# A change to a kernel

A Trainium2 kernel in raw Bass. Each change is traced through the code before it is run; then its result is given, and at the end why.

## The inputs

From the reference program:

~~~python
D_MODEL = 1024
BATCH = 1
SEQ = 256
DEPTH = 2
N_MIXERS = 3
Q_BLOCK = 128
ROPE_THETA = 500000.0
EPS = 1e-6
MAX_POS_OFFSET = 4096
SB_HEADS = 8
SB_HEAD_DIM = D_MODEL // SB_HEADS
MLA_HEADS = 8
MLA_Q_LORA = 256
MLA_KV_LORA = 128
MLA_NOPE_DIM = 128
MLA_ROPE_DIM = 64
MLA_V_DIM = D_MODEL // MLA_HEADS
DSA_HEADS = 8
DSA_KV_HEADS = 2
DSA_HEAD_DIM = 128
DSA_ROT_DIM = DSA_HEAD_DIM // 4
IDX_HEADS = 8
IDX_DIM = 64
IDX_ROT_DIM = IDX_DIM // 4
DSA_TOPK_MAX = 256
DSA_IN_WIDTH = (DSA_HEADS * DSA_HEAD_DIM + 2 * DSA_KV_HEADS * DSA_HEAD_DIM
                + IDX_HEADS * IDX_DIM + IDX_DIM + IDX_HEADS)
D_FF = 2816
N_EXPERTS = 8
TOP_K = 2
D_FF_EXPERT = 1408
kernel_name = 'hybrid_sb_mla_dsa_moe_adaln'
_drawn_inputs = setup_inputs
def setup_inputs(seed: int = 0) -> dict:
    key = jax.random.key(seed)
    keys = iter(jax.random.split(key, 40))
    def nrm(shape, scale):
        return jax.random.normal(next(keys), shape, jnp.float32) * scale
    def gain(shape):
        return 1.0 + nrm(shape, 0.02)
    d = D_MODEL
    n_a, n_b, n_c = _n_layers_of(N_MIXERS, 0), _n_layers_of(N_MIXERS, 1), _n_layers_of(N_MIXERS, 2)
    n_dense, n_moe = _n_layers_of(2, 0), _n_layers_of(2, 1)
    x = nrm((BATCH, SEQ, d), 1.0)
    c = nrm((BATCH, d), 1.0)
    offset = jax.random.randint(next(keys), (BATCH, 1), 0, MAX_POS_OFFSET, dtype=jnp.int32)
    positions = offset + jnp.arange(SEQ, dtype=jnp.int32)[None, :]
    return {
        'x': x,
        'c': c,
        'positions': positions,
        'ada_w': nrm((DEPTH, d, 6 * d), 0.5 * d ** -0.5),
        'ada_b': nrm((DEPTH, 6 * d), 0.02),
        'norm_g': gain((DEPTH, 4, d)),
        'sb_w_in': nrm((n_a, d, 3 * SB_HEADS * SB_HEAD_DIM), d ** -0.5),
        'sb_w_out': nrm((n_a, SB_HEADS * SB_HEAD_DIM, d), (SB_HEADS * SB_HEAD_DIM) ** -0.5),
        'mla_w_in': nrm((n_b, d, MLA_Q_LORA + MLA_KV_LORA + MLA_ROPE_DIM), d ** -0.5),
        'mla_g_q': gain((n_b, MLA_Q_LORA)),
        'mla_w_q_up': nrm((n_b, MLA_Q_LORA, MLA_HEADS * (MLA_NOPE_DIM + MLA_ROPE_DIM)), MLA_Q_LORA ** -0.5),
        'mla_g_kv': gain((n_b, MLA_KV_LORA)),
        'mla_w_kv_up': nrm((n_b, MLA_KV_LORA, MLA_HEADS * (MLA_NOPE_DIM + MLA_V_DIM)), MLA_KV_LORA ** -0.5),
        'mla_w_out': nrm((n_b, MLA_HEADS * MLA_V_DIM, d), (MLA_HEADS * MLA_V_DIM) ** -0.5),
        'dsa_w_in': nrm((n_c, d, DSA_IN_WIDTH), d ** -0.5),
        'dsa_g_kidx': gain((n_c, IDX_DIM)),
        'dsa_w_out': nrm((n_c, DSA_HEADS * DSA_HEAD_DIM, d), (DSA_HEADS * DSA_HEAD_DIM) ** -0.5),
        'ffn_w_gu': nrm((n_dense, d, 2 * D_FF), d ** -0.5),
        'ffn_w_down': nrm((n_dense, D_FF, d), D_FF ** -0.5),
        'moe_w_router': nrm((n_moe, d, N_EXPERTS), d ** -0.5),
        'moe_b_router': nrm((n_moe, N_EXPERTS), 0.01),
        'moe_w_gu': nrm((n_moe, N_EXPERTS, d, 2 * D_FF_EXPERT), d ** -0.5),
        'moe_w_down': nrm((n_moe, N_EXPERTS, D_FF_EXPERT, d), D_FF_EXPERT ** -0.5),
    }
def setup_inputs(seed=0):
    import zlib
    import numpy as np
    out = dict(_drawn_inputs(seed))
    spreads = {}
    factors = {'mla_g_q': 5.632, 'mla_g_kv': 3.383, 'moe_b_router': 3.139}
    for name, (base, spread) in spreads.items():
        noise = np.random.default_rng([zlib.crc32(name.encode()), seed]).standard_normal(out[name].shape)
        drawn = base * np.exp(spread * noise) if base else spread * noise
        out[name] = __import__('jax').numpy.asarray(drawn.astype(out[name].dtype))
    for name, factor in factors.items():
        out[name] = (out[name] * factor).astype(out[name].dtype)
    return out
~~~

## The kernel

This version passes the check below. Parts that the changes do not touch are left out, as marked.

~~~python
from contextlib import ExitStack
import concourse.bass as bass
from concourse import mybir
F32 = mybir.dt.float32
F32R = mybir.dt.float32r
I32 = mybir.dt.int32
ALU = mybir.AluOpType
ACT = mybir.ActivationFunctionType
AX = mybir.AxisListType
P = 128
T = 256
TC = T // P
D = 1024
DC = D // P
EPS = 1e-6
SB_H = 8
FF = 2816
FG = FF // 256
FC = FF // P
MLA_H = 8
QL, KVL, NOPE, ROPE = 256, 128, 128, 64
HR = ROPE // 2
MLA_IN = QL + KVL + ROPE
QW = NOPE + ROPE
KVW = 2 * P
E = 8
EF = 1408
EFC = EF // P
EW = (4, 4, 3)
EG = len(EW)
ED = (EFC + 1) // 2
VISITS = 2 * E
CAP = P
R = 6
PIECE = 2048
NEG = -1.0e30
MAGIC = 12582912.0
TWO_PI = 6.283185307179586
PI_A, PI_B = 6.28125, 0.0019350051879882812
PI_C = TWO_PI - PI_A - PI_B
PI_MAX = 3.1415925
COND_ROW = 20
NROWS = 21
def trunk(nc, x_d, c_d, pos_d, ada_w, ada_b, norm_g, sb_w_in, sb_w_out, mla_w_in, mla_g_q, mla_w_q_up,
# ... lines 45 to 49 left out
    def add_ada(layer, third, k):
        stream.append(("ada", (layer, third, k), ada_w[layer][k * P:(k + 1) * P, third * 2048:third * 2048 + 2048],
                       (2048,)))
    def add_weight(name, src, shape):
        first.setdefault(name, len(weight_no))
        weight_no[len(stream)] = len(weight_no)
        stream.append(("weight", name, src, shape))
# ... lines 57 to 90 left out
    NG = 4 * EG
    NK = NG + ED
# ... lines 93 to 96 left out
    def expert_piece(e, k):
        if k < NG:
            j, q = divmod(k, 4)
            return moe_w_gu[e, q, :, 4 * f0[j] * P:4 * (f0[j] * P + gw[j])], (2, 2, gw[j])
        d = k - NG
        return moe_w_down[e, :, 2 * d * D:(2 * d + dk[d]) * D], (dk[d], D)
    def piece_elems(shape):
        n = 1
        for s in shape:
            n *= s
        return n
    ctx = ExitStack()
    with ctx:
        cursor = [(nc.sbuf_base + 63) // 32 * 32]
        def sb(name, shape, dt=F32, at=None):
            if at is None:
                at = cursor[0]
                cursor[0] += (4 * piece_elems(shape[1:]) + 31) // 32 * 32
            return nc.alloc_sbuf_tensor_at(name, shape, dt, offset=at)
# ... lines 116 to 130 left out
        before = sb("before", [P, P])
# ... lines 132 to 171 left out
        count_f = sb("count_f", [P, 1])
        slot_no = sb("slot_no", [P, P])
        from_last = sb("from_last", [P, 1])
        last_slot = sb("slot_in_last", [P, 2, TC])
        in_last = sb("in_last", [P, 2, TC])
        wt_last = sb("wt_last", [P, TC])
        n_last = sb("n_last", [P, 1], I32)
        acc_at = cursor[0]
        acc = sb("acc", [P, 6 * D])
        base = cursor[0]
        t32 = sb("t32", [P, DC, T], at=base + 36864)
        junk = sb("junk", [P, D], at=base)
        v0 = sb("v0", [P, TC, D], at=base)
        qkT = sb("qkT", [P, SB_H, 2 * T], at=base + 8192)
        stick = [sb(f"stick{g}", [P, 4, 3, P], at=base + 24576 + 6144 * g) for g in range(2)]
        gT_hi = sb("gT_hi", [P, FC, T], F32R, at=base)
        gT_lo = sb("gT_lo", [P, FC, T], F32R, at=base + 22528)
        hid = [sb(f"hid{b}", [P, 2, T], at=xhat_at + 2048 * b) for b in range(2)]
        qn = sb("qn", [P, TC, MLA_H * QW], at=base)
        kvn = sb("kvn", [P, TC, MLA_H * KVW], at=base + 12288)
        lat = sb("lat", [P, TC, QL + KVL], at=base + 28672)
        kr = sb("kr", [P, TC, ROPE], at=base + 31744)
        cT = sb("cT", [P, 3, T], at=base + 32256)
        cT_hi = sb("cT_hi", [P, 3, T], F32R, at=base + 35328)
        cT_lo = sb("cT_lo", [P, 3, T], F32R, at=base + 38400)
        krT = sb("krT", [ROPE, T], at=base + 41472)
        rt = sb("rt", [P, 4, MLA_H, HR], at=xhat_at)
        prob0 = sb("prob0", [P, 4, 3, P], at=base + 35328)
        prob1 = sb("prob1", [P, 4, 3, P], at=base + 28672)
        prob = [prob0, prob1]
        qnT = sb("qnT", [P, MLA_H, T], at=hT_at)
        knT = sb("knT", [P, MLA_H, T], at=hT_at + 8192)
        qrT = sb("qrT", [ROPE, MLA_H, T], at=acc_at)
        nmax = sb("nmax", [P, 2, TC, 4], at=base + 42496)
        psum_p = sb("psum_p", [P, 2, TC, 4], at=base + 42560)
        rsum = sb("rsum", [P, 2, TC, 4], at=base + 42624)
        xe_in = sb("xe_in", [P, D], at=base)
        ysb = sb("ysb", [P, D], at=base + 4096)
        xe32 = sb("xe32", [P, DC, P], at=base + 8192)
        xe_hi = sb("xe_hi", [P, DC, P], F32R, at=base + 12288)
        xe_lo = sb("xe_lo", [P, DC, P], F32R, at=base + 16384)
        eT_hi = sb("eT_hi", [P, EFC, P], F32R, at=base + 20480)
        eT_lo = sb("eT_lo", [P, EFC, P], F32R, at=base + 26112)
        esil = [sb(f"esil{b}", [P, 512], at=base + 31744 + 2048 * b) for b in range(2)]
        ehid = [sb(f"ehid{b}", [P, 512], at=base + 35840 + 2048 * b) for b in range(2)]
        lgT = sb("lgT", [E, T], at=acc_at + 2048)
        mjunk = sb("mjunk", [P, D], at=acc_at + 4096)
        y_of = sb("y_of", [P, 2, TC, D], at=hT_at)
        macc = sb("macc", [P, TC, D], at=base)
        yl_hi = sb("yl_hi", [P, D], F32R, at=base + 8192)
        yl_lo = sb("yl_lo", [P, D], F32R, at=base + 12288)
        sel = sb("sel", [P, TC, P], at=acc_at + 1024)
        selT = sb("selT", [P, T], F32R, at=acc_at + 2048)
        NB = 3
        m_hi = w_hi + [sb("m_hi2", [P, PIECE], F32R, at=acc_at + 8192)]
        m_lo = w_lo + [sb("m_lo2", [P, PIECE], F32R, at=acc_at + 16384)]
        x_rows = nc.dram_tensor("x_rows", [(VISITS + 1) * P, D], F32, kind="Internal").ap()
        y_rows = nc.dram_tensor("y_rows", [(VISITS + 1) * P, D], F32, kind="Internal").ap()
        assert base + 45056 <= nc.sbuf_usable_end, (base, nc.sbuf_usable_end)
        ps = ctx.enter_context(nc.psum_tensor("ps", [P, 8, 512], F32))
        def sem(name):
            return ctx.enter_context(nc.semaphore(name))
# ... lines 234 to 238 left out
        consts, idn = sem("consts"), sem("idn")
        s_lat = sem("s_lat")
        c0_done = sem("c0_done")
        freqT, freq_ok = sem("freqT"), sem("freq_ok")
        rowsT = sem("rowsT")
        cols_ok = sem("cols_ok")
        cond_ok = sem("cond_ok")
        mod_mm, mod_ok = sem("mod_mm"), sem("mod_ok")
        gate_mm, gain_ok, gate_ok = sem("gate_mm"), sem("gain_ok"), sem("gate_ok")
        ss_done, var_done, root_done = sem("ss_done"), sem("var_done"), sem("root_done")
        rstd_done = sem("rstd_done")
        x_done = sem("x_done")
        xhat_done = sem("xhat_done")
        tr_done = sem("tr_done")
        t_done, hThi, hTlo = sem("t_done"), sem("hThi"), sem("hTlo")
        ev_qkv = sem("ev_qkv")
        z_mm, ln_ok, sp_ok = sem("z_mm"), sem("ln_ok"), sem("sp_ok")
        sp_masked, tail_mm, a_ok, a_masked, pv_mm = (sem("sp_masked"), sem("tail_mm"), sem("a_ok"),
                                                     sem("a_masked"), sem("pv_mm"))
        oT_hi, oT_lo = sem("oT_hi"), sem("oT_lo")
        sil_ok, hid_ok = sem("sil_ok"), sem("hid_ok")
        gThi, gTlo = sem("gThi"), sem("gTlo")
        trig_a, trig_ok = sem("trig_a"), sem("trig_ok")
        lat_ok, lat_T, cT_ok, cThi, cTlo = sem("lat_ok"), sem("lat_T"), sem("cT_ok"), sem("cThi"), sem("cTlo")
        ev_q, ev_kv, rope_ok = sem("ev_q"), sem("ev_kv"), sem("rope_ok")
        qT_mm, qT_ok, kT_mm, kT_ok = sem("qT_mm"), sem("qT_ok"), sem("kT_mm"), sem("kT_ok")
        rT_mm, rT_a, rT_d = sem("rT_mm"), sem("rT_a"), sem("rT_d")
        s_mm, smax_ok, exp_ok, prob_ok, pT_mm, pT_ok = (sem("s_mm"), sem("smax_ok"), sem("exp_ok"),
                                                        sem("prob_ok"), sem("pT_mm"), sem("pT_ok"))
        lg_mm, wt_a, wt_ok, member_ok, pos_mm, visit_ok = (sem("lg_mm"), sem("wt_a"), sem("wt_ok"),
                                                           sem("member_ok"), sem("pos_mm"), sem("visit_ok"))
        row_ok, s_rows_x, s_xe, comb_ok = sem("row_ok"), sem("s_rows_x"), sem("s_xe"), sem("comb_ok")
        s_blank = sem("s_blank")
        sel_ok, sel_mm, selT_ok = sem("sel_ok"), sem("sel_mm"), sem("selT_ok")
        ylhi, yllo, yl_mm = sem("ylhi"), sem("yllo"), sem("yl_mm")
        s_y, s_ylast, s_yof = sem("s_y"), sem("s_ylast"), sem("s_yof")
        wr_cut, lgT_mm, lgT_ok = sem("wr_cut"), sem("lgT_mm"), sem("lgT_ok")
        dve_step, act_step = sem("dve_step"), sem("act_step")
        e_xT, e_t, e_xhi, e_xlo = sem("e_xT"), sem("e_t"), sem("e_xhi"), sem("e_xlo")
        e_sil, e_hid, e_hidT, e_ghi, e_glo = (sem("e_sil"), sem("e_hid"), sem("e_hidT"), sem("e_ghi"),
                                              sem("e_glo"))
        e_y, e_blank = sem("e_y"), sem("e_blank")
        filled, total = [], [0] * R
        for n in range(N0 + NK):
            total[n % R] += 16
            filled.append(total[n % R])
        before_visits = [max([filled[n] for n in range(r, N0, R)]) for r in range(R)]
        per_visit = [total[r] - before_visits[r] for r in range(R)]
        def wait_piece(eng, n):
            eng.wait_ge(landed[n % R], filled[n])
        def wait_expert_piece(eng, i, k):
            v, k = divmod(k, NK)
            n = N0 + k
            eng.wait_ge(landed[n % R], filled[n] + per_visit[n % R] * v + per_visit[n % R] * i)
        def slot(n, shape):
            return ring[n % R][:, 0:piece_elems(shape)]
        def load(eng, n, src, shape):
            eng.dma_start(slot(n, shape), src).then_inc(landed[n % R], 16)
        def chain(eng, step_sem):
            count = [0]
            def link(ins):
                ins.then_inc(step_sem, 1)
                count[0] += 1
                eng.wait_ge(step_sem, count[0])
            return link
# ... lines 304 to 317 left out
            def visit_experts(lo, hi):
                with sp.Fori(lo, hi) as i:
                    for k in range(NK):
                        sp.wait_ge(freed, N0 + k - R + 1 + NK * i)
                        src, shape = expert_piece(i - lo, k)
                        load(sp, N0 + k, src, shape)
# ... lines 324 to 329 left out
        def _(pool):
            pool.memset(ones[:, :], 1.0).then_inc(consts, 1)
            pool.memset(neg_one[:, :], -1.0).then_inc(consts, 1)
            pool.memset(blank[:, :], 0.0).then_inc(consts, 1)
            pool.memset(causal[:, :], 0.0).then_inc(consts, 1)
            pool.memset(ident[:, :], 0.0).then_inc(consts, 1)
            pool.iota(row_of[:, :], pattern=[[P, E]], base=0, channel_multiplier=0,
                      allow_small_or_imprecise_dtypes=True).then_inc(consts, 1)
            pool.iota(eight[:, :], pattern=[[-1, E]], base=E, channel_multiplier=0,
                      allow_small_or_imprecise_dtypes=True).then_inc(consts, 1)
            pool.wait_ge(consts, 7)
            pool.affine_select(out=ident[:, :], in_=ident[:, :], compare_op=ALU.not_equal, fill=1.0, base=0,
                               pattern=[[-1, P]], channel_multiplier=1).then_inc(idn, 1)
            pool.affine_select(out=neg_ge[:, :], in_=neg_one[:, :], compare_op=ALU.is_ge, fill=0.0, base=0,
                               pattern=[[-1, P]], channel_multiplier=1).then_inc(consts, 1)
            pool.affine_select(out=before[:, :], in_=ones[:, :], compare_op=ALU.is_gt, fill=0.0, base=0,
                               pattern=[[1, P]], channel_multiplier=-1).then_inc(consts, 1)
            pool.affine_select(out=causal[:, :], in_=causal[:, :], compare_op=ALU.is_ge, fill=NEG, base=0,
                               pattern=[[-1, P]], channel_multiplier=1).then_inc(consts, 1)
            for n, g in enumerate((1, 0)):
                for ready, masked in ((sp_ok, sp_masked), (a_ok, a_masked)):
                    pool.wait_ge(ready, n + 1)
                    for b in (0, 2):
                        pool.affine_select(out=stick[g][:, :, b, :], in_=stick[g][:, :, b, :], compare_op=ALU.is_gt,
                                           fill=0.0, base=0, pattern=[[0, 4], [1, P]], channel_multiplier=-1)\
                            .then_inc(masked, 1)
            pool.iota(slot_no[:, :], pattern=[[1, P]], base=0, channel_multiplier=0,
                      allow_small_or_imprecise_dtypes=True).then_inc(consts, 1)
            pool.wait_ge(s_blank, 32)
            pool.wait_ge(row_ok, 1)
            for r in range(2):
                for c in range(TC):
                    n = TC * r + c
                    pool.indirect_dma_start(x_rows, bass.IndirectOffsetOnAxis(ap=row_in[:, n:n + 1], axis=0),
                                            xhat[:, c, :], None).then_inc(s_rows_x, 16)
            pool.wait_ge(s_rows_x, 16 * 2 * TC)
            pool.dma_start(xe_in[:, :], x_rows[0:P, :]).then_inc(s_xe, 16)
            pool.wait_ge(visit_ok, 1)
            last = pool.value_load(n_last[0:1, 0:1], min_val=E - 1, max_val=2 * E - 1)
            with pool.Fori(0, last) as i:
                pool.wait_ge(e_y, i + 1)
                pool.dma_start(y_rows.rearrange("(v p) n -> v p n", p=P)[i], ysb[:, :]).then_inc(s_y, 16)
                pool.wait_ge(s_y, 16 * i + 16)
                pool.wait_ge(e_xT, 2 * i + 2)
                pool.dma_start(xe_in[:, :], x_rows.rearrange("(v p) n -> v p n", p=P)[i + 1]).then_inc(s_xe, 16)
            pool.wait_ge(e_y, last + 1)
            pool.dma_start(y_rows.rearrange("(v p) n -> v p n", p=P)[last], ysb[:, :]).then_inc(s_ylast, 16)
            pool.wait_ge(row_ok, 2)
            pool.wait_ge(s_ylast, 16)
            for c in range(TC):
                for r in range(2):
                    n = TC * r + c
# ... lines 382 to 385 left out
        def _(act):
# ... lines 387 to 396 left out
            def hi(m):
                n = no_of[m]
                wait_piece(act, n)
                if m >= 2:
                    act.wait_ge(used, m - 1)
                cols_n = piece_elems(stream[n][3])
                act.activation(w_hi[m % 2][:, 0:cols_n], ring[n % R][:, 0:cols_n], ACT.Copy).then_inc(hi_done, 1)
            def squares(u, c, src, out=junk):
                if TC * u + c:
                    act.wait_ge(ss_done, TC * u + c)
                dst = out[:, 0:piece_elems(src.shape[1:])]
                if len(src.shape) == 3:
                    dst = dst.rearrange("p (a b) -> p a b", a=src.shape[1])
                act.activation(dst, src, ACT.Square, accum_out=ssq[:, u, c:c + 1]).then_inc(ss_done, 1)
            def root(u, c):
                act.wait_ge(var_done, TC * u + c + 1)
                act.activation(rstd[:, u, c:c + 1], ssq[:, u, c:c + 1], ACT.Sqrt).then_inc(root_done, 1)
            def branch_squares(u, q, b0, m, out=junk):
                for c in range(TC):
                    if c == 0:
                        act.wait_ge(c0_done, (q + 1) // 2 if q < 7 else 3)
                    else:
                        act.wait_ge(used, m + 1)
                    squares(q, c, ps[:, b0 + 2 * c:b0 + 2 * c + 2, :], out)
                    root(q, c)
                for c in range(TC):
                    act.wait_ge(x_done, TC * x_norm[u] + c + 1)
                    squares(u, c, x[:, c, :], out)
                    root(u, c)
            x_norm = {2: 0, 4: 1, 8: 2}
            warmed = [0]
            def warm(func):
                act.activation(warm_out[:, warmed[0]:warmed[0] + 1], ones[0:1, 0:1], func)
                warmed[0] += 1
            def modulated_hi(v):
                for b in range(4):
                    act.wait_ge(t_done, 4 * v + b + 1)
                    act.activation(hT_hi[:, 2 * b:2 * b + 2, :], t32[:, 2 * b:2 * b + 2, :], ACT.Copy)\
                        .then_inc(hThi, 1)
            def gain(n, w, b0):
                act.wait_ge(gate_mm, n + 1)
                act.activation(gate[w][:, :].rearrange("p (a b) -> p a b", a=2), ps[:, b0:b0 + 2, :],
                               ACT.Copy).then_inc(gain_ok, 1)
            def head_hi(g, n):
                act.wait_ge(pv_mm, n + 1)
                act.activation(hT_hi[:, 4 * g:4 * g + 4, :], ps[:, 4 * g:4 * g + 4, 0:T], ACT.Copy).then_inc(oT_hi, 1)
            act.wait_ge(consts, 1)
            warm(ACT.Silu)
# ... lines 445 to 455 left out
            def stick_hi(g):
                act.wait_ge(z_mm, 2 - g)
                link(act.activation(stick[g][:, :, :, :].rearrange("p h b n -> p h (b n)"),
                                    ps[:, 4 * g:4 * g + 4, 0:3 * P], ACT.Abs))
                link(act.activation(stick[g][:, :, :, :], stick[g][:, :, :, :], ACT.Exp, scale=-1.0))
                act.activation(stick[g][:, :, :, :], stick[g][:, :, :, :], ACT.Ln, bias=1.0).then_inc(ln_ok, 1)
            def stick_exp(g):
                act.wait_ge(tail_mm, 2 - g)
                act.activation(stick[g][:, :, :, :], ps[:, 4 * g:4 * g + 4, 0:3 * P].rearrange(
                    "p h (b n) -> p h b n", b=3), ACT.Exp).then_inc(a_ok, 1)
            for g in range(6):
# ... lines 467 to 470 left out
                for b in range(2):
                    if g < 4:
                        s, h = g // 2, 4 * (g % 2) + 2 * b
                        act.activation(qkT[:, h:h + 2, s * T:(s + 1) * T],
                                       ps[:, 2 * g + b, :].rearrange("p (a t) -> p a t", a=2), ACT.Copy,
                                       scale=(float(P) ** -0.5 if s == 0 else 1.0)).then_inc(ev_qkv, 1)
                    else:
                        act.activation(v0[:, b, (g - 4) * 512:(g - 3) * 512], ps[:, 2 * (g - 4) + b, :], ACT.Copy)\
                            .then_inc(ev_qkv, 1)
                if g == 1:
# ... lines 481 to 484 left out
            M = first["sb_out"]
# ... lines 486 to 501 left out
            M = first["gu"]
            def g_hi(j):
                act.wait_ge(hid_ok, j + 1)
                act.activation(gT_hi[:, 2 * j:2 * j + 2, :], hid[j % 2][:, :, :], ACT.Copy).then_inc(gThi, 1)
            for j in range(FG):
                hi(M + 2 * j + 2)
# ... lines 508 to 515 left out
            M = first["down"]
# ... lines 517 to 523 left out
            M = first["mla_in"]
# ... lines 525 to 530 left out
                squares(5, c, ps[:, c, 0:QL])
            for c in range(TC):
                squares(6, c, ps[:, c, QL:QL + KVL])
            for u in (5, 6):
                for c in range(TC):
                    root(u, c)
            gain(2, 0, 6)
            act.wait_ge(cT_ok, 1)
            act.activation(cT_hi[:, :, :], cT[:, :, :], ACT.Copy).then_inc(cThi, 1)
            hi(M + 4)
            for u in range(2):
                act.wait_ge(used, M + 3 + u)
                for c in range(TC):
                    for s in range(2):
                        act.activation(qn[:, c, u * 768 + s * 384:u * 768 + (s + 1) * 384],
                                       ps[:, 4 * (1 - u) + 2 * c + s, 0:384], ACT.Copy,
                                       scale=float(QW) ** -0.5).then_inc(ev_q, 1)
            act.wait_ge(used, M + 5)
            for c in (1, 0):
                for s in range(4):
                    act.activation(kvn[:, c, s * 512:(s + 1) * 512], ps[:, 4 * c + s, :], ACT.Copy).then_inc(ev_kv, 1)
            act.wait_ge(qT_mm, 1)
            act.activation(qnT[:, :, :].rearrange("p (b a) t -> p b (a t)", b=4), ps[:, 4:8, :], ACT.Copy)\
                .then_inc(qT_ok, 1)
            act.wait_ge(rT_mm, 1)
            act.activation(qrT[:, :, :].rearrange("p (b a) t -> p b (a t)", b=4), ps[0:ROPE, 4:8, :], ACT.Copy)\
                .then_inc(rT_a, 1)
            M = first["mla_out"]
            hi(M)
            hi(M + 1)
            for g in range(2):
                act.wait_ge(smax_ok, g + 1)
                for h in range(4):
                    act.activation(prob[g][:, h, 0, :], prob[g][:, h, 0, :], ACT.Exp, bias=nmax[:, g, 0, h:h + 1],
                                   accum_out=psum_p[:, g, 0, h:h + 1]).then_inc(exp_ok, 1)
                    act.activation(prob[g][:, h, 1:3, :], prob[g][:, h, 1:3, :], ACT.Exp, bias=nmax[:, g, 1, h:h + 1],
                                   accum_out=psum_p[:, g, 1, h:h + 1]).then_inc(exp_ok, 1)
            for g in range(2):
                head_hi(g, 2 + g)
            for k in range(2, 4):
                hi(M + k)
            warm(ACT.Sqrt)
            branch_squares(8, 7, 0, M + 3, mjunk)
            modulated_hi(3)
            act.activation(wr_hi[:, :, :], wr[:, :, :], ACT.Copy).then_inc(wr_cut, 1)
            def ehi(i, k):
                wait_expert_piece(act, i, k)
                act.wait_ge(used, M0 + max(k - NB + 1, 0) + NK * i)
                n_c = piece_elems(expert_piece(0, k % NK)[1])
                act.activation(m_hi[k % NB][:, 0:n_c], ring[(N0 + k) % R][:, 0:n_c], ACT.Copy).then_inc(hi_done, 1)
            ehi(0, 0)
            ehi(0, 1)
# ... lines 583 to 589 left out
            def x_half(n, b):
                act.wait_ge(e_xT, n + b + 1)
                for a in range(4):
                    k = 4 * b + a
                    ins = act.activation(xe32[:, k, :], ps[:, 1 + 2 * b, a * P:(a + 1) * P], ACT.Identity,
                                         scale=scale[:, 3, k:k + 1], bias=shift[:, 3, k:k + 1])
                ins.then_inc(e_t, 1)
                act.wait_ge(e_t, n + b + 1)
                act.activation(xe_hi[:, 4 * b:4 * b + 4, :], xe32[:, 4 * b:4 * b + 4, :], ACT.Copy).then_inc(e_xhi, 1)
            def y_out(n):
                act.wait_ge(used, n)
                act.activation(ysb[:, :].rearrange("p (a b) -> p a b", a=2), ps[:, 6:8, :], ACT.Copy).then_inc(e_y, 1)
            act.wait_ge(sel_mm, 1)
            act.activation(selT[:, :], ps[:, 5, 0:T], ACT.Copy).then_inc(selT_ok, 1)
            x_half(0, 0)
            x_half(0, 1)
# ... lines 606 to 608 left out
            def visit_hi(i, more):
                def sil(j):
                    act.wait_ge(used, M0 + 4 * j + 4 + NK * i)
                    if j >= 2:
                        act.wait_ge(e_hid, EG * i + j - 1)
                    act.activation(esil[j % 2][:, 0:gw[j]], ps[:, 2 * j, 0:gw[j]], ACT.Silu).then_inc(e_sil, 1)
                def eg_hi(j):
                    act.wait_ge(e_hidT, EG * i + j + 1)
                    act.activation(eT_hi[:, f0[j]:f0[j] + EW[j], :].rearrange("p a b -> p (a b)"),
                                   ps[:, 2 * j, 0:gw[j]], ACT.Copy).then_inc(e_ghi, 1)
                y_out(M0 + NK * i)
                for j in range(EG):
# ... lines 621 to 642 left out
            for a in range(2):
                act.activation(yl_hi[:, a * 512:(a + 1) * 512], ps[:, 6 + a, :], ACT.Copy).then_inc(ylhi, 1)
            warm(ACT.Sqrt)
            for c in range(TC):
# ... lines 647 to 649 left out
            for c in range(TC):
                act.wait_ge(x_done, 3 * TC + c + 1)
                act.dma_start(out_d[0, c * P:(c + 1) * P, :], x[:, c, :]).then_inc(s_out, 16)
            act.wait_ge(s_out, 32)
        @block.vector
        def _(dve):
            link = chain(dve, dve_step)
            pieces = [0]
            def lo(m):
                n = no_of[m]
                assert n == pieces[0], (n, pieces)
                pieces[0] += 1
                dve.wait_ge(hi_done, m + 1)
                cols_n = piece_elems(stream[n][3])
                dve.tensor_tensor(w_lo[m % 2][:, 0:cols_n], ring[n % R][:, 0:cols_n],
                                  w_hi[m % 2][:, 0:cols_n].bitcast(F32), ALU.subtract).then_inc(freed, 1)
# ... lines 666 to 679 left out
            def mean_square(u, c, width):
                dve.wait_ge(ss_done, TC * u + c + 1)
                dve.tensor_scalar(ssq[:, u, c:c + 1], ssq[:, u, c:c + 1], 1.0 / width, EPS, ALU.mult, ALU.add)\
                    .then_inc(var_done, 1)
            def inverse_root(u, c, width):
                dve.wait_ge(root_done, TC * u + c + 1)
                dve.reciprocal(rstd[:, u, c:c + 1], rstd[:, u, c:c + 1]).then_inc(rstd_done, 1)
            def rms(u, c, width):
                mean_square(u, c, width)
                inverse_root(u, c, width)
                dve.wait_ge(rstd_done, TC * u + c + 1)
            def normalise(u):
                if u == 0:
                    dve.wait_ge(s_x, 16)
                for c in range(TC):
                    rms(u, c, D)
                    dve.tensor_scalar(xhat[:, c, :], x[:, c, :], rstd[:, u, c:c + 1], None, ALU.mult)\
                        .then_inc(xhat_done, 1)
            def modulated(v, between=()):
                def cut(b):
                    dve.wait_ge(hThi, 4 * v + b + 1)
                    dve.tensor_tensor(hT_lo[:, 2 * b:2 * b + 2, :], t32[:, 2 * b:2 * b + 2, :],
                                      hT_hi[:, 2 * b:2 * b + 2, :].bitcast(F32), ALU.subtract).then_inc(hTlo, 1)
                for b in range(4):
                    dve.wait_ge(tr_done, 4 * v + b + 1)
# ... lines 705 to 712 left out
            def mod_cols(v, b):
                l, w = divmod(v, 2)
                dve.wait_ge(mod_mm, v + 1)
                dve.tensor_tensor(shift[:, v, :], ps[:, b, 0:DC], cols[:, :, 6 * l + 3 * w], ALU.add)
                link(dve.tensor_tensor(scale[:, v, :], ps[:, b, DC:2 * DC], cols[:, :, 6 * l + 3 * w + 1], ALU.add))
                dve.scalar_tensor_tensor(scale[:, v, :], scale[:, v, :], 1.0, cols[:, :, 12 + 4 * l + 2 * w],
                                         ALU.add, ALU.mult).then_inc(mod_ok, 1)
                dve.wait_ge(mod_ok, v + 1)
            def gate_rows(n, w, b0):
                dve.wait_ge(gain_ok, n + 1)
                dve.wait_ge(gate_mm, n + 1)
                g = gate[w][:, :].rearrange("p (a b) -> p a b", a=2)
                dve.tensor_tensor(g, ps[:, b0:b0 + 2, :], g, ALU.mult).then_inc(gate_ok, 1)
            def residual(q, u, srcs, w):
                for c in range(TC):
                    rms(u, c, D)
                    dst, g = xhat[:, c, :], gate[w][:, :]
                    if len(srcs[c].shape) == 3:
                        dst, g = (a.rearrange("p (a b) -> p a b", a=2) for a in (dst, g))
                    link(dve.scalar_tensor_tensor(dst, srcs[c], rstd[:, u, c:c + 1], g, ALU.mult, ALU.mult))
                    dve.tensor_tensor(x[:, c, :], x[:, c, :], xhat[:, c, :], ALU.add).then_inc(x_done, 1)
                dve.wait_ge(x_done, TC * (q + 1))
            def head_lo(g, n):
                dve.wait_ge(oT_hi, n + 1)
                dve.tensor_tensor(hT_lo[:, 4 * g:4 * g + 4, :], ps[:, 4 * g:4 * g + 4, 0:T],
                                  hT_hi[:, 4 * g:4 * g + 4, :].bitcast(F32), ALU.subtract).then_inc(oT_lo, 1)
# ... lines 739 to 770 left out
            def softplus(g):
                dve.wait_ge(ln_ok, 2 - g)
                flat = stick[g][:, :, :, :].rearrange("p h b n -> p h (b n)")
                dve.scalar_tensor_tensor(flat, ps[:, 4 * g:4 * g + 4, 0:3 * P], 0.0, flat, ALU.max, ALU.add)\
                    .then_inc(sp_ok, 1)
# ... lines 776 to 779 left out
            M = first["sb_out"]
# ... lines 781 to 801 left out
            M = first["gu"]
            def g_lo(j):
                dve.wait_ge(gThi, j + 1)
                dve.tensor_tensor(gT_lo[:, 2 * j:2 * j + 2, :], hid[j % 2][:, :, :],
                                  gT_hi[:, 2 * j:2 * j + 2, :].bitcast(F32), ALU.subtract).then_inc(gTlo, 1)
# ... lines 807 to 819 left out
            M = first["down"]
# ... lines 821 to 827 left out
            M = first["mla_in"]
# ... lines 829 to 853 left out
            dve.tensor_tensor(cT_lo[:, :, :], cT[:, :, :], cT_hi[:, :, :].bitcast(F32), ALU.subtract).then_inc(cTlo, 1)
            lo(M + 4)
            dve.wait_ge(trig_ok, 1)
            dve.wait_ge(lat_ok, 1)
            def rotate(x1, x2, cos, sin, t):
                dve.tensor_tensor(t[0], x1, cos, ALU.mult)
                dve.tensor_tensor(t[1], x2, sin, ALU.mult)
                dve.tensor_tensor(t[2], x2, cos, ALU.mult)
                link(dve.tensor_tensor(t[3], x1, sin, ALU.mult))
                dve.tensor_tensor(x1, t[0], t[1], ALU.subtract)
                return dve.tensor_tensor(x2, t[2], t[3], ALU.add)
            for c in range(TC):
                link(rotate(kr[:, c, 0:HR], kr[:, c, HR:ROPE], trig[:, 0, c, :], trig[:, 1, c, :],
                            [rt[:, n, 0, :] for n in range(4)]))
            dve.wait_ge(ev_q, 8)
            for c in range(TC):
                q = qn[:, c, :].rearrange("p (h w) -> p h w", h=MLA_H)
                cos, sin = (trig[:, s, c, :].unsqueeze(1).broadcast_to([P, MLA_H, HR]) for s in range(2))
                ins = rotate(q[:, :, NOPE:NOPE + HR], q[:, :, NOPE + HR:QW], cos, sin, [rt[:, n, :, :] for n in range(4)])
                if c + 1 < TC:
                    link(ins)
            ins.then_inc(rope_ok, 1)
            dve.wait_ge(kT_mm, 1)
            dve.tensor_copy(knT[:, :, :].rearrange("p (b a) t -> p b (a t)", b=4), ps[:, 0:4, :]).then_inc(kT_ok, 1)
            dve.wait_ge(rT_mm, 2)
            dve.tensor_copy(krT[:, :], ps[0:ROPE, 0, 0:T]).then_inc(rT_d, 1)
            M = first["mla_out"]
            lo(M)
            lo(M + 1)
            for g in range(2):
                dve.wait_ge(s_mm, g + 1)
                sc = ps[:, 4 * g:4 * g + 4, 0:3 * P].rearrange("p h (b n) -> p h b n", b=3)
                dve.tensor_copy(prob[g][:, :, 1, :], sc[:, :, 1, :])
                link(dve.tensor_tensor(prob[g][:, :, 0, :], sc[:, :, 0, :],
                                       causal[:, :].unsqueeze(1).broadcast_to([P, 4, P]), ALU.add))
                link(dve.tensor_tensor(prob[g][:, :, 2, :], sc[:, :, 2, :],
                                       causal[:, :].unsqueeze(1).broadcast_to([P, 4, P]), ALU.add))
                dve.tensor_reduce(nmax[:, g, 0, :], prob[g][:, :, 0, :], AX.X, ALU.max, negate=True)
                dve.tensor_reduce(nmax[:, g, 1, :], prob[g][:, :, 1:3, :].rearrange("p h b n -> p h (b n)"), AX.X,
                                  ALU.max, negate=True).then_inc(smax_ok, 1)
            for g in range(2):
                dve.wait_ge(exp_ok, 8 * (g + 1))
                link(dve.reciprocal(rsum[:, g, :, :], psum_p[:, g, :, :]))
                dve.tensor_tensor(prob[g][:, :, 0, :], prob[g][:, :, 0, :],
                                  rsum[:, g, 0, :].unsqueeze(2).broadcast_to([P, 4, P]), ALU.mult)
                late = prob[g][:, :, 1:3, :].rearrange("p h b n -> p h (b n)")
                dve.tensor_tensor(late, late, rsum[:, g, 1, :].unsqueeze(2).broadcast_to([P, 4, 2 * P]),
                                  ALU.mult).then_inc(prob_ok, 1)
            for g in range(2):
                dve.wait_ge(pT_mm, g + 1)
                dve.tensor_copy(prob[g][:, :, :, :].rearrange("p h b n -> p h (b n)"),
# ... lines 905 to 915 left out
            def elo(i, k):
                dve.wait_ge(hi_done, M0 + k + 1 + NK * i)
                n_c = piece_elems(expert_piece(0, k % NK)[1])
                dve.tensor_tensor(m_lo[k % NB][:, 0:n_c], ring[(N0 + k) % R][:, 0:n_c],
                                  m_hi[k % NB][:, 0:n_c].bitcast(F32), ALU.subtract).then_inc(freed, 1)
# ... lines 921 to 926 left out
            def best(logits, top, one):
                def both(step):
                    step(0)
                    link(step(1))
                both(lambda c: dve.max(top[:, c, :], logits[:, c, :]))
                both(lambda c: dve.scalar_tensor_tensor(eq[:, c, :], logits[:, c, :], top[:, c, 0:1], eight[:, :],
                                                        ALU.is_equal, ALU.mult))
                both(lambda c: dve.max(kmax[:, c, :], eq[:, c, :]))
                both(lambda c: dve.tensor_scalar(one[:, c, :], eq[:, c, :], kmax[:, c, 0:1], None, ALU.is_equal))
# ... lines 936 to 972 left out
            def combine(c):
                dve.wait_ge(s_yof, 64)
                link(dve.tensor_scalar(macc[:, c, :], y_of[:, 0, c, :], wt[:, 0, c:c + 1], None, ALU.mult))
                link(dve.scalar_tensor_tensor(macc[:, c, :], y_of[:, 1, c, :], wt[:, 1, c:c + 1], macc[:, c, :], ALU.mult,
                                              ALU.add))
            def x_lo(n, b):
                dve.wait_ge(e_xhi, n + b + 1)
                dve.tensor_tensor(xe_lo[:, 4 * b:4 * b + 4, :], xe32[:, 4 * b:4 * b + 4, :],
                                  xe_hi[:, 4 * b:4 * b + 4, :].bitcast(F32), ALU.subtract).then_inc(e_xlo, 1)
# ... lines 982 to 989 left out
                def times_up(j):
                    dve.wait_ge(e_sil, EG * i + j + 1)
                    dve.tensor_tensor(ehid[j % 2][:, 0:gw[j]], esil[j % 2][:, 0:gw[j]], ps[:, 2 * j + 1, 0:gw[j]],
                                      ALU.mult).then_inc(e_hid, 1)
                def eg_lo(j):
                    dve.wait_ge(e_ghi, EG * i + j + 1)
                    out = eT_lo[:, f0[j]:f0[j] + EW[j], :].rearrange("p a b -> p (a b)")
                    hi = eT_hi[:, f0[j]:f0[j] + EW[j], :].bitcast(F32).rearrange("p a b -> p (a b)")
                    dve.tensor_tensor(out, ps[:, 2 * j, 0:gw[j]], hi, ALU.subtract).then_inc(e_glo, 1)
# ... lines 999 to 1033 left out
            for c in range(TC):
# ... lines 1035 to 1037 left out
                dve.scalar_tensor_tensor(x[:, c, :], xhat[:, c, :], rstd[:, 9, c:c + 1], x[:, c, :], ALU.mult,
                                         ALU.add).then_inc(x_done, 1)
            assert pieces[0] == N0
        @block.tensor
        def _(pe):
            def three(out, a_hi, a_lo, b_hi, b_lo, start, stop):
                pe.matmul(out, a_hi, b_lo, start=start, stop=False)
                pe.matmul(out, a_hi, b_hi, start=False, stop=False)
                return pe.matmul(out, a_lo, b_hi, start=False, stop=stop)
# ... lines 1047 to 1076 left out
            def transpose_xhat(v):
                for c in range(TC):
                    pe.wait_ge(xhat_done, TC * v + c + 1)
                    for b in range(4):
                        for a in range(2):
                            k = 2 * b + a
                            ins = pe.transpose(ps[:, b, a * T + c * P:a * T + (c + 1) * P],
                                               xhat[:, c, k * P:(k + 1) * P], ident[:, :])
                        if c + 1 == TC:
                            ins.then_inc(tr_done, 1)
            def mod_columns(v, b):
                l, w = divmod(v, 2)
                for s in range(2):
                    for k in range(DC):
                        ins = pe.matmul(ps[:, b, s * DC + k:s * DC + k + 1],
                                        acc[:, (3 * w + s) * D + k * P:(3 * w + s) * D + (k + 1) * P],
                                        ones[:, 0:1], start=True, stop=True)
                ins.then_inc(mod_mm, 1)
            def gate_spread(l, w, b0):
                s = 3 * w + 2
                for a in range(2):
                    pe.matmul(ps[:, b0 + a, :], ones[:, :], acc[:, s * D + a * 512:s * D + (a + 1) * 512],
                              start=True, stop=False)
                    pe.matmul(ps[:, b0 + a, :], ident[0:NROWS, 6 * l + s:6 * l + s + 1].to_broadcast([NROWS, P]),
                              rows[0:NROWS, a * 512:(a + 1) * 512], start=False, stop=True)
                for a in range(2):
                    r = 12 + 4 * l + 2 * w + 1
                    ins = pe.matmul(ps[:, b0 + 2 + a, :], ident[0:NROWS, r:r + 1].to_broadcast([NROWS, P]),
                                    rows[0:NROWS, a * 512:(a + 1) * 512], start=True, stop=True)
                ins.then_inc(gate_mm, 1)
            def ada_ready(l, thirds):
                pe.wait_ge(freed, ada_no[(l, thirds, DC - 1)] + 1)
            def bank(base_, step):
                return lambda c: ps[:, base_ + step * c, :]
# ... lines 1111 to 1118 left out
            def keep_clock(n):
                for _ in range(n):
                    pe.matmul(ps[:, 7, 0:P], ones[:, :], ones[:, :], start=True, stop=True)
# ... lines 1122 to 1127 left out
            for g in range(4):
                for h in range(2):
                    if g == 0:
                        pe.wait_ge(hTlo, 2 * h + 2)
                    if g == 2:
                        pe.wait_ge(mod_ok, 1)
                    product_T(2 * g + h, 4 * h, 2 * g, h == 0, h == 1)
                if g == 0:
# ... lines 1136 to 1140 left out
            def scores_T(g):
                for h in range(4 * g, 4 * g + 4):
                    pe.matmul(ps[:, h, 0:T], qkT[:, h, T:T + P], qkT[:, h, 0:T], start=True, stop=False,
                              skip_group_check=True)
                    ins = pe.matmul(ps[:, h, T:T + P], qkT[:, h, T + P:2 * T], qkT[:, h, P:T], start=False,
                                    stop=False, skip_group_check=True)
                ins.then_inc(z_mm, 1)
            def tails(g):
                pe.wait_ge(sp_masked, 2 * (2 - g))
                for h in range(4):
                    o, s = ps[:, 4 * g + h, :], stick[g][:, h, :, :].rearrange("p b n -> p (b n)")
                    pe.matmul(o[:, 0:T], neg_ge[:, :], s[:, 0:T], start=False, stop=False, skip_group_check=True)
                    pe.matmul(o[:, P:T], neg_one[:, :], s[:, T:T + P], start=False, stop=False, skip_group_check=True)
                    ins = pe.matmul(o[:, T:T + P], neg_ge[:, :], s[:, T:T + P], start=False, stop=True,
                                    skip_group_check=True)
                ins.then_inc(tail_mm, 1)
            def weighted_values(g, p, value):
                for h in range(4):
                    o, s = ps[:, 4 * g + h, :], p[g][:, h, :, :].rearrange("p b n -> p (b n)")
                    pe.matmul(o[:, 0:T], value(0, 4 * g + h), s[:, 0:T], start=True, stop=False, skip_group_check=True)
                    ins = pe.matmul(o[:, P:T], value(1, 4 * g + h), s[:, T:T + P], start=False, stop=True,
                                    skip_group_check=True)
                ins.then_inc(pv_mm, 1)
            def value0(c, h):
                return v0[:, c, h * P:(h + 1) * P]
# ... lines 1166 to 1177 left out
            M = first["sb_out"]
# ... lines 1179 to 1191 left out
            mod_columns(1, 0)
            pe.wait_ge(mod_ok, 2)
            transpose_xhat(1)
            gate_spread(0, 1, 4)
            M = first["gu"]
            for j in range(FG):
                if j >= 2:
                    pe.wait_ge(hid_ok, j - 1)
                for h in range(2):
                    if j == 0:
                        pe.wait_ge(hTlo, 6 + 2 * h)
                    product_T(M + 2 * j + h, 4 * h, 2 * (j % 2), h == 0, h == 1)
            M = first["down"]
# ... lines 1205 to 1213 left out
            M = first["mla_in"]
            for h in range(2):
                pe.wait_ge(hTlo, 10 + 2 * h)
                product(M + h, 4 * h, [(0, MLA_IN, lambda c: ps[:, c, 0:MLA_IN])], hT_hi, hT_lo, h == 0, h == 1)
            pe.wait_ge(mod_ok, 3)
            gate_spread(1, 0, 4)
            pe.wait_ge(lat_ok, 1)
# ... lines 1221 to 1239 left out
            pe.wait_ge(ev_kv, 4)
            for h in range(MLA_H):
                for c in range(TC):
                    ins = pe.transpose(ps[:, 4 + h // 2, (h % 2) * T + c * P:(h % 2) * T + (c + 1) * P],
                                       qn[:, c, h * QW:h * QW + NOPE], ident[:, :])
            ins.then_inc(qT_mm, 1)
            pe.wait_ge(ev_kv, 8)
            for h in range(MLA_H):
                for c in range(TC):
                    ins = pe.transpose(ps[:, h // 2, (h % 2) * T + c * P:(h % 2) * T + (c + 1) * P],
                                       kvn[:, c, h * KVW:h * KVW + NOPE], ident[:, :])
            ins.then_inc(kT_mm, 1)
            pe.wait_ge(qT_ok, 1)
            pe.wait_ge(rope_ok, 1)
            for h in range(MLA_H):
                for c in range(TC):
                    ins = pe.transpose(ps[0:ROPE, 4 + h // 2, (h % 2) * T + c * P:(h % 2) * T + (c + 1) * P],
                                       qn[:, c, h * QW + NOPE:(h + 1) * QW], ident[:, :])
            ins.then_inc(rT_mm, 1)
            pe.wait_ge(kT_ok, 1)
            for c in range(TC):
                ins = pe.transpose(ps[0:ROPE, 0, c * P:(c + 1) * P], kr[:, c, :], ident[:, :])
            ins.then_inc(rT_mm, 1)
            pe.wait_ge(rT_d, 1)
            pe.wait_ge(rT_a, 1)
            for g in range(2):
                for h in range(4 * g, 4 * g + 4):
                    for q0, o, keys in ((0, ps[:, h, 0:P], P), (P, ps[:, h, P:3 * P], T)):
                        pe.matmul(o, qnT[:, h, q0:q0 + P], knT[:, h, 0:keys], start=True, stop=False)
                        ins = pe.matmul(o, qrT[:, h, q0:q0 + P], krT[:, 0:keys], start=False, stop=True)
                ins.then_inc(s_mm, 1)
            for g in range(2):
                pe.wait_ge(prob_ok, g + 1)
                for h in range(4):
                    for b in range(3):
                        ins = pe.transpose(ps[:, 4 * g + h, b * P:(b + 1) * P], prob[g][:, h, b, :], ident[:, :])
                ins.then_inc(pT_mm, 1)
            for g in range(2):
                pe.wait_ge(pT_ok, g + 1)
                weighted_values(g, prob, lambda c, h: kvn[:, c, h * KVW + NOPE:(h + 1) * KVW])
            pe.wait_ge(oT_lo, 4)
            M = first["mla_out"]
            for g in range(2):
                for h in range(2):
                    product(M + 2 * g + h, 4 * h, [(0, 512, bank(g, 2))], hT_hi, hT_lo, h == 0, h == 1, g + h == 2)
            mod_columns(3, 4)
            transpose_xhat(3)
            pe.wait_ge(hTlo, 16)
            pe.wait_ge(wr_cut, 2)
            for k in range(DC):
                for a in (wr_lo, wr_hi):
# ... lines 1291 to 1307 left out
            ins.then_inc(pos_mm, 1)
            pe.wait_ge(mod_ok, 4)
            gate_spread(1, 1, 4)
            def turn_x(n, b):
                for a in range(4):
                    k = 4 * b + a
                    ins = pe.transpose(ps[:, 1 + 2 * b, a * P:(a + 1) * P], xe_in[:, k * P:(k + 1) * P], ident[:, :])
                ins.then_inc(e_xT, 1)
# ... lines 1316 to 1359 left out
                def turn(j):
                    pe.wait_ge(e_hid, EG * i + j + 1)
                    for a in range(EW[j]):
                        ins = pe.transpose(ps[:, 2 * j, a * P:(a + 1) * P], ehid[j % 2][:, a * P:(a + 1) * P],
                                           ident[:, :])
                    ins.then_inc(e_hidT, 1)
# ... lines 1366 to 1396 left out
def kernel(**inputs):
# ... lines 1398 to 1402 left out
    def given(name, a):
        a = np.ascontiguousarray(a)
        arrays["in_" + name] = a
        args.append(nc.dram_tensor("in_" + name, a.shape, mybir.dt.from_np(a.dtype), kind="ExternalInput").ap())
    def square(w):
        return w.reshape(2, 4, P, w.shape[1] // 512, 512).transpose(3, 0, 2, 1, 4).reshape(-1, 2, P, 2048)
    def gate_up(w):
        return w.reshape(2, 4, P, 2, FG, 256).transpose(4, 0, 2, 1, 3, 5).reshape(FG, 2, P, 2048)
    def expert_gate_up(w):
        w = w.reshape(E, 4, 2, P, 2, EF)
        parts, f = [], 0
        for n in EW:
            parts.append(w[..., f:f + n * P].transpose(0, 1, 3, 2, 4, 5).reshape(E, 4, P, 4 * n * P))
            f += n * P
        return np.concatenate(parts, axis=3)
# ... lines 1418 to 1430 left out
    for name in ("x", "c", "positions", "ada_w", "ada_b", "norm_g", "sb_w_in", "sb_w_out", "mla_w_in", "mla_g_q",
                 "mla_w_q_up", "mla_g_kv", "mla_w_kv_up", "mla_w_out", "ffn_w_gu", "ffn_w_down", "moe_w_router",
                 "moe_b_router", "moe_w_gu", "moe_w_down"):
        given(name, lay[name](a[name]) if name in lay else a[name])
    given("inv_freq", (np.float32(500000.0) ** (-np.arange(0, ROPE, 2, dtype=np.float32) / np.float32(ROPE)))
          .astype(np.float32)[None, :])
    out = nc.dram_tensor("out", (1, T, D), F32, kind="ExternalOutput").ap()
# ... lines 1438 to 1440 left out
~~~

## The check

Each version is built for the chip and then run in the instruction-level simulator with its race detector on. The run must end, and the outputs must be finite and agree with the reference within bounds. A version can fail by a data race, a semaphore race, a deadlock, NaN or inf, wrong values, a read of memory that it has not written, or a refusal by the build. The simulator fills memory that was never written with NaN and refuses most reads of bytes that still belong to an earlier tile.

## Change 1, to the kernel above

~~~diff
--- before.py
+++ after.py
@@ -194,14 +194,14 @@
         cT = sb("cT", [P, 3, T], at=base + 32256)
         cT_hi = sb("cT_hi", [P, 3, T], F32R, at=base + 35328)
         cT_lo = sb("cT_lo", [P, 3, T], F32R, at=base + 38400)
-        krT = sb("krT", [ROPE, T], at=base + 41472)
+        krT = sb("krT", [P, T], at=base + 41472)
         rt = sb("rt", [P, 4, MLA_H, HR], at=xhat_at)
         prob0 = sb("prob0", [P, 4, 3, P], at=base + 35328)
         prob1 = sb("prob1", [P, 4, 3, P], at=base + 28672)
         prob = [prob0, prob1]
         qnT = sb("qnT", [P, MLA_H, T], at=hT_at)
         knT = sb("knT", [P, MLA_H, T], at=hT_at + 8192)
-        qrT = sb("qrT", [ROPE, MLA_H, T], at=acc_at)
+        qrT = sb("qrT", [P, MLA_H, T], at=acc_at)
         nmax = sb("nmax", [P, 2, TC, 4], at=base + 42496)
         psum_p = sb("psum_p", [P, 2, TC, 4], at=base + 42560)
         rsum = sb("rsum", [P, 2, TC, 4], at=base + 42624)
@@ -262,7 +262,7 @@
         lat_ok, lat_T, cT_ok, cThi, cTlo = sem("lat_ok"), sem("lat_T"), sem("cT_ok"), sem("cThi"), sem("cTlo")
         ev_q, ev_kv, rope_ok = sem("ev_q"), sem("ev_kv"), sem("rope_ok")
         qT_mm, qT_ok, kT_mm, kT_ok = sem("qT_mm"), sem("qT_ok"), sem("kT_mm"), sem("kT_ok")
-        rT_mm, rT_a, rT_d = sem("rT_mm"), sem("rT_a"), sem("rT_d")
+        rT_mm, rT_a, rT_d, pad_ok = sem("rT_mm"), sem("rT_a"), sem("rT_d"), sem("pad_ok")
         s_mm, smax_ok, exp_ok, prob_ok, pT_mm, pT_ok = (sem("s_mm"), sem("smax_ok"), sem("exp_ok"),
                                                         sem("prob_ok"), sem("pT_mm"), sem("pT_ok"))
         lg_mm, wt_a, wt_ok, member_ok, pos_mm, visit_ok = (sem("lg_mm"), sem("wt_a"), sem("wt_ok"),
@@ -353,6 +353,12 @@
                         pool.affine_select(out=stick[g][:, :, b, :], in_=stick[g][:, :, b, :], compare_op=ALU.is_gt,
                                            fill=0.0, base=0, pattern=[[0, 4], [1, P]], channel_multiplier=-1)\
                             .then_inc(masked, 1)
+            pool.wait_ge(mod_ok, 3)
+            pool.wait_ge(hTlo, 12)
+            pool.memset(krT[ROPE:P, :], 0.0).then_inc(pad_ok, 1)
+            pool.wait_ge(pad_ok, 1)
+            pool.memset(qrT[ROPE:P, :, :], 0.0).then_inc(pad_ok, 1)
+            pool.wait_ge(pad_ok, 2)
             pool.iota(slot_no[:, :], pattern=[[1, P]], base=0, channel_multiplier=0,
                       allow_small_or_imprecise_dtypes=True).then_inc(consts, 1)
             pool.wait_ge(s_blank, 32)
@@ -553,7 +559,7 @@
             act.activation(qnT[:, :, :].rearrange("p (b a) t -> p b (a t)", b=4), ps[:, 4:8, :], ACT.Copy)\
                 .then_inc(qT_ok, 1)
             act.wait_ge(rT_mm, 1)
-            act.activation(qrT[:, :, :].rearrange("p (b a) t -> p b (a t)", b=4), ps[0:ROPE, 4:8, :], ACT.Copy)\
+            act.activation(qrT[0:ROPE, :, :].rearrange("p (b a) t -> p b (a t)", b=4), ps[0:ROPE, 4:8, :], ACT.Copy)\
                 .then_inc(rT_a, 1)
             M = first["mla_out"]
             hi(M)
@@ -876,7 +882,7 @@
             dve.wait_ge(kT_mm, 1)
             dve.tensor_copy(knT[:, :, :].rearrange("p (b a) t -> p b (a t)", b=4), ps[:, 0:4, :]).then_inc(kT_ok, 1)
             dve.wait_ge(rT_mm, 2)
-            dve.tensor_copy(krT[:, :], ps[0:ROPE, 0, 0:T]).then_inc(rT_d, 1)
+            dve.tensor_copy(krT[0:ROPE, :], ps[0:ROPE, 0, 0:T]).then_inc(rT_d, 1)
             M = first["mla_out"]
             lo(M)
             lo(M + 1)
@@ -1262,6 +1268,7 @@
             ins.then_inc(rT_mm, 1)
             pe.wait_ge(rT_d, 1)
             pe.wait_ge(rT_a, 1)
+            pe.wait_ge(pad_ok, 2)
             for g in range(2):
                 for h in range(4 * g, 4 * g + 4):
                     for q0, o, keys in ((0, ps[:, h, 0:P], P), (P, ps[:, h, P:3 * P], T)):
~~~

### Trace

1. The diff, hunk by hunk.
 - `krT` becomes [128, 256] at base+41472 and `qrT` becomes [128, 8, 256] at acc_at. Offsets and bytes per partition are unchanged.
 - A semaphore `pad_ok` is added.
 - Pool, after the `stick` masks, waits `mod_ok` 3 and `hTlo` 12. It zeroes `krT[64:128]` and `qrT[64:128]`, each with an increment and a wait on `pad_ok`, ahead of the `slot_no` iota.
 - The ACT copy now writes `qrT[0:ROPE]`, and the DVE copy writes `krT[0:ROPE, :]`.
 - PE adds `pe.wait_ge(pad_ok, 2)` before the score matmuls, which now contract all 128 partitions of `qrT` and `krT`.

2. Are all the bytes read by the new matmuls written?
 - For `qrT`, partitions 0-63 come from `qrT[0:ROPE, :, :]`: 8x256 = 2048 values, source `ps[0:ROPE, 4:8, :]` = 4x512 = 2048. Partitions 64-127 come from the memset of all 8x256.
 - For `krT`, partitions 0-63 come from `ps[0:ROPE, 0, 0:T]`, 256 values, and partitions 64-127 from the other memset.
 - PE waits `rT_d` 1, `rT_a` 1 and `pad_ok` 2 before `s_mm` work starts. Two Pool increments reach exactly 2.
 - Head 0 with q0=0 reads `qrT[:, 0, 0:128]` and `krT[:, 0:128]`. Head 4 reads index 4 of 8. Head 7 with q0=128 reads `qrT[:, 7, 128:256]` and `krT[:, 0:256]`. All are inside the tensors and covered.

3. Does the wider contraction change values? Rows 64-127 contribute 0 times 0. The NaN of unwritten memory is excluded because both operands are zeroed. The output shape is still 128 by 128 or 128 by 256 in one bank, and both operands are F32 starting at partition 0, as in the preceding `qnT`/`knT` matmul. Scores stay the same.

4. Does the `qrT` memset destroy live `acc` data? It covers 8x256x4 = 8192 bytes, acc columns 0-2047.
 - `mod_columns(2, b)` has l=1, w=0 and reads acc columns 0-2047, exactly these bytes. Its last matmul increments `mod_mm` to 3. `mod_cols` waits `mod_mm` v+1 = 3 and only then increments `mod_ok` to 3. PE matmuls complete in order, so Pool's `mod_ok` 3 follows every one of those reads.
 - `gate_spread(1, 0, 4)` has s=2 and reads columns 2048-3071, bytes 8192-12287, which start where the memset ends. It may run beside the memset without overlap.
 - `mod_columns(3, 4)` reads columns 3072-5119 and `gate_spread(1, 1, 4)` reads s=2 of w=1, columns 5120-6143. Neither touches the memset.
 - An ada piece of third 0 fills columns 0-2047. Layer 1's third 0 must be summed before `mod_columns(2)`. Thirds 1 and 2 start at byte 8192, so late accumulation there would be harmless. The accumulation lines are left out, but those destinations follow from `third * 2048`.

5. Does the `krT` memset, base+41472 to 42496, hit something live?
 - `t32` spans base+36864 to 45056. Its elements k=4 (40960-41984) and k=5 (41984-43008) overlap it. In `modulated(2)`, ACT reads `t32` before `hThi` 9 to 12, and each DVE `cut(b)` waits `hThi` 4v+b+1 before reading and incrementing `hTlo`. Value 12 = 4x3 means the fourth cut of v=2 is done, so all reads of v=2 by both engines precede the memset.
 - `gT_lo` spans base+22528 to 45056, used by the dense down product. The PE transposes that feed `modulated(2)` follow that product in PE order, so `hTlo` 12 follows its reads as well.
 - Neighbours in the MLA phase: `cT_lo` ends at 38400+3072 = 41472, `prob0` ends at 35328+6144 = 41472, and `nmax` starts at 42496. The memset fits the gap exactly. `cT_hi`, `kr`, `lat` and `kvn` all end below it.

6. Could either memset race with the two copies into the same tensors? The copies stay in partitions 0-63 and the memsets in 64-127. Bytes are disjoint, so no order is required.

7. Who reuses the upper partitions afterwards?
 - `mjunk` at acc_at+4096 is written by ACT's `branch_squares(8, 7, 0, M + 3, mjunk)`, after the c=0 half of the last attention output product. That product follows the scores on PE, and PE waited for `pad_ok`. `sel`, `lgT` and `selT` belong to routing, later still.
 - `t32` of `modulated(3)` waits `tr_done`, raised by `transpose_xhat(3)`, which PE issues after the scores and completes in order.
 - `m_hi2` starts at acc_at+8192, past `qrT`.
 Thus memset to `pad_ok` to PE to later writers forms one chain.

8. Can the added Pool waits deadlock? Before `hTlo` 12, what do others need from Pool? The masks `sp_masked` and `a_masked` are issued earlier. The printed later Pool products, `slot_no`, `s_rows_x`, `s_xe`, `s_y` and `s_ylast`, serve the MoE. The `slot_no` increment is the 11th on `consts` (7, then 8, 9, 10, then 11); a wait for 11 before MLA would hang, but it would also have to precede any use of `slot_no`, a routing table. The engine waits on it lie in omitted lines and are not guessed at; the printed wait is only `act.wait_ge(consts, 1)`. PE's own `hTlo` waits of 10 and 12 and `mod_ok` 3 come before `pad_ok` in its stream, and DVE's increments need nothing from the padding. No printed cycle exists.

9. Are the semaphore waits well formed? `hTlo` and `mod_ok` are raised by DVE alone in order, to 16 and 4. Pool's thresholds, `mod_ok` 3 and then `hTlo` 12, are passed in that order even if Pool arrives late. `pad_ok` is raised by Pool only, with a wait between the increments.

10. Are the new operands legal? The memsets write SBUF from partition 64 for 64 partitions, not PSUM, so the Trainium skill's bar on GPSIMD touching PSUM is respected. A late Pool memset cannot overwrite data: consumers are held by `pad_ok`. Space does not grow, since both tensors use explicit `at=` offsets with the same row bytes.

11. Weighing: no fault was found. The riskiest new access is the `qrT` memset over the first 8192 bytes of `acc`, closed by `pool.wait_ge(mod_ok, 3)`; the `krT` memset over `t32` is closed by `pool.wait_ge(hTlo, 12)`. The remaining doubt is an unseen early wait on `consts`. The forecast is a pass.

Verdict before the run: it passes the check (chance of passing: 91 in 100).

### Result

The version passed the check. It also gave the right result on a Trainium2 chip.

## Why change 1 passed

A near version failed with a data race:

~~~text
RaceCondition: Serialization hazard (Pool instruction with Q7 core 0 writing SBUF partitions 64-79 then Pool instruction with Q7 core 4 writing SBUF partitions 64-79): the earlier instruction is Pool instruction #26 and engine Pool is only synchronized with Pool instructions through #24 when the current instruction issues; two Q7 cores both reading, or both writing, the same 16 SBUF partitions at the same time can corrupt data and hang the Pool engine (seen on trn2 hardware). Make the Pool engine wait for the earlier instruction's completion before it issues the current one.
Earlier instruction:
[cut]
~~~

From that version to this one:

~~~diff
--- before.py
+++ after.py
@@ -355,7 +355,9 @@
                             .then_inc(masked, 1)
             pool.wait_ge(mod_ok, 3)
-            pool.wait_ge(x_done, 2 * TC)
+            pool.wait_ge(hTlo, 12)
             pool.memset(krT[ROPE:P, :], 0.0).then_inc(pad_ok, 1)
+            pool.wait_ge(pad_ok, 1)
             pool.memset(qrT[ROPE:P, :, :], 0.0).then_inc(pad_ok, 1)
+            pool.wait_ge(pad_ok, 2)
             pool.iota(slot_no[:, :], pattern=[[1, P]], base=0, channel_multiplier=0,
                       allow_small_or_imprecise_dtypes=True).then_inc(consts, 1)
~~~

The easiest place to break is between Pool instructions. `pool.memset(qrT[ROPE:P, :, :], 0.0)` starts at partition 64. The `slot_no` iota after it starts at partition 0 and covers all 128. Q7 cores count from the operand's start, so core 0 writes partitions 64-79 in the memset and core 4 writes them in the iota. `pool.wait_ge(pad_ok, 2)` holds the iota until both memsets complete.

The near version lacks both `pad_ok` waits in Pool. Its message has core 0 and then core 4 writing partitions 64-79, with Pool synchronized only through #24 while the earlier instruction is #26. Only the padding memsets start at partition 64 in the printed Pool code, and the `slot_no` iota is the next Pool compute instruction that starts at 0, so the pair is a padding memset and that iota.

The deciding rule is the message's: two cores must not write the same 16 partitions at once. The Trainium skill's GPSIMD engine reference adds that consecutive Pool instructions are no barrier between cores. The two memsets share start 64 and hence the core map.

On the entering side, the `stick` masks start at 0. The `sp_masked` ones are ordered by PE's printed wait in `tails` and the later work leading to `mod_ok` 3. The last ones increment `a_masked`, and the wait on it lies in left-out lines; the message names no pair with them.

`pool.wait_ge(hTlo, 12)` also keeps the `krT` memset off live `t32` bytes, which `x_done` 4 precedes; that fault alone is not run.

The trace in hindsight. The forecast was right. Steps 4, 5 and 7 closed the aliasing with `acc`, `t32` and later writers. The main risk was missed: step 9 took the `pad_ok` waits only as well-formed counts, and step 10 tested only PSUM legality, so the change of core map at the `slot_no` iota was never examined.

Step 8 is false in "the printed wait is only `act.wait_ge(consts, 1)`": `pool.wait_ge(consts, 7)` is printed too.

Step 5 rested partly on left-out down and `modulated` lines, step 4 on left-out ada accumulation, and step 8 on unseen `consts` waits. The pass settles, for the simulator, the doubt about an early `consts` wait causing a deadlock.

To carry over. When a Pool compute instruction is added on operands starting at a partition other than its neighbours', map the Q7 cores from each start partition, and check that a completion wait separates it from the Pool instructions before and after it that touch the same partitions.
